# A change to a kernel

A Trainium2 kernel in raw Bass. Each change is traced through the code before it is run; then its result is given, and at the end why.

## The inputs

From the reference program:

~~~python
D_MODEL = 1024
BATCH = 1
SEQ = 256
DEPTH = 2
HEAD_DIM = 64
N_SB_HEADS = 12
SB_WIDTH = N_SB_HEADS * HEAD_DIM
N_MEM_HEADS = 4
MEM_WIDTH = N_MEM_HEADS * HEAD_DIM
MEM_TOKENS = 256
MIX_WIDTH = SB_WIDTH + MEM_WIDTH
POOL_WINDOWS = (2, 4, 8, 16)
N_POOL_GROUPS = len(POOL_WINDOWS)
POOL_WIDTH = SB_WIDTH
POOL_GROUP = POOL_WIDTH // N_POOL_GROUPS
D_FF = -(-8 * D_MODEL // (3 * 256)) * 256
SB_BLOCK = 128
N_A_LAYERS = DEPTH // 2
N_B_LAYERS = DEPTH - N_A_LAYERS
EPS = 1e-6
DEPTH_2 = 1
N_HEADS_A = 8
N_IDX_HEADS = 8
IDX_DIM = 32
TOPK_TOKENS = 256
N_HEADS_B = 8
N_KV_GROUPS_B = 2
HEADS_PER_GROUP = N_HEADS_B // N_KV_GROUPS_B
CMP_BLOCK = 32
CMP_STRIDE = 16
CMP_HIDDEN = 128
SLC_BLOCK = 64
N_SLC_BLOCKS = 16
WINDOW = 512
FORCED_SCORE = 1.0e4
N_BUCKETS = 32
MAX_DISTANCE = 128
D_FF_2 = 4 * D_MODEL
Q_BLOCK_A = 128
Q_BLOCK_B = 64
W_QA = N_HEADS_A * HEAD_DIM
W_KA = HEAD_DIM
W_VA = HEAD_DIM
W_QI = N_IDX_HEADS * IDX_DIM
W_KI = IDX_DIM
W_WI = N_IDX_HEADS
def setup_inputs(seed=0):
    out = dict(first_inputs(seed))
    for name, value in second_inputs(seed + 1).items():
        if name != "x":
            out[name + "_2"] = value
    return out
def setup_inputs(seed=0):
    import zlib
    import numpy as np
    out = dict(_drawn_inputs(seed))
    spreads = {}
    factors = {'mem_norm': 8.0,
     'kv_norm': 2.841,
     'b_norm_mix': 4.897,
     'norm_mix_2': 3.283,
     'cmp_pe_k_2': 8.0,
     'cmp_pe_v_2': 3.078,
     'norm_mlp_2': 3.141,
     'norm_final_2': 2.727}
    for name, (base, spread) in spreads.items():
        noise = np.random.default_rng([zlib.crc32(name.encode()), seed]).standard_normal(out[name].shape)
        drawn = base * np.exp(spread * noise) if base else spread * noise
        out[name] = __import__('jax').numpy.asarray(drawn.astype(out[name].dtype))
    for name, factor in factors.items():
        out[name] = (out[name] * factor).astype(out[name].dtype)
    return out
~~~

## The kernel

This version passes the check below. Parts that the changes do not touch are left out, as marked.

~~~python
from contextlib import ExitStack
import numpy as np
import concourse.bass as bass
from concourse import mybir
S = 256
D = 1024
P = 128
KC = D // P
FF1 = 2816
FF2 = 4096
SB = 768
HD = 64
UNIT = 2048
# ... lines 14 to 26 left out
U0, G0, EMPTIED_BY, PAIR = {}, {}, [], []
_u = 0
for _n, _c, _g, _e in JOBS:
    U0[_n], G0[_n] = _u, len(EMPTIED_BY)
# ... lines 31 to 34 left out
def emptied(g, engine):
    return EMPTIED_BY[:g + 1].count(engine)
# ... lines 37 to 39 left out
NGROW = 8 * len(GAMMAS) + SB // P
# ... lines 41 to 44 left out
A0 = {"mem_a": 0, "mem_b": 4, "nsa": 8, "dsa": 24}
O0 = {"mem_a": 0, "sb": 2, "mem_b": 8, "nsa": 10, "dsa": 14}
def build(nc, A):
# ... lines 48 to 50 left out
    with ctx:
        def sem(name):
            return ctx.enter_context(nc.semaphore(name))
        first = (nc.sbuf_base + 31) // 32 * 32
        plan = {"at": 0}
        def place(name, cols, dt=fp32, at=None):
            if at is None:
                at = plan["at"]
# ... lines 59 to 64 left out
        a_hi = place("a_hi", KC * S, f32r)
        a_lo = place("a_lo", KC * S, f32r)
        m_hi = place("m_hi", KC * S, f32r)
        m_lo = place("m_lo", KC * S, f32r)
        ident = place("ident", P)
        ident_r = place("ident_r", P, f32r)
        gam = place("gam", NGROW + 2)
# ... lines 72 to 77 left out
        kvm = place("kvm", 2 * 2 * 512)
# ... lines 79 to 99 left out
        projA = over("projA", 2 * D)
        memx = over("memx", 2 * D)
        qTA = over("qTA", 512)
        mkTA = over("mkTA", 512)
        poolT = over("poolT", 8 * S)
        poolM = over("poolM", 2 * 4 * S)
        wgrp = over("wgrp", 8 * 192)
        stage = over("stage", 512 + 16)
        gamrow = over("gamrow", P)
        relb = over("relb", 16)
        onehot = over("onehot", 512)
# ... lines 111 to 128 left out
        ps = ctx.enter_context(nc.psum_tensor("ps", [P, 8, 512], fp32))
        L0, TB, OB = 4, 6, 2
        s_raw = [sem(f"raw_loaded{i}") for i in range(NRAW)]
        s_hi, s_lo, s_mm = sem("hi_split"), sem("lo_split"), sem("unit_multiplied")
        s_gact, s_gdve = sem("groups_emptied_act"), sem("groups_emptied_dve")
        s_x, s_mem, s_cst, s_pin, s_out = (sem(n) for n in ("x_loaded", "mem_loaded", "consts_loaded",
                                                                  "pool_loaded", "out_stored"))
        s_tabp, s_tab, s_tabd, s_strip = sem("table_product"), sem("table_copied"), sem("table_stored"), sem("strips_loaded")
# ... lines 137 to 139 left out
        s_dve, s_act = sem("dve_chain"), sem("act_chain")
        s_gfin, s_tin, s_sbc = sem("final_gamma_loaded"), sem("table_inputs_loaded"), sem("sb_consts_loaded")
        s_pool, s_poolc, s_grp = sem("pooled"), sem("pooled_copied"), sem("grouped")
        s_ghi, s_glo = sem("grouped_hi"), sem("grouped_lo")
        s_qk, s_qkc = sem("qk_transposed"), sem("qk_copied")
        s_lg, s_m, s_e, s_p = sem("logits"), sem("row_max"), sem("exps"), sem("probs")
        s_pt, s_ptc, s_pv = sem("probs_transposed"), sem("probsT_copied"), sem("values_mixed")
        s_ohi, s_olo = sem("pair_hi"), sem("pair_lo")
        s_z, s_abs, s_sbe, s_sbl, s_tri, s_wt, s_sbpv = (sem(n) for n in ("sb_scores", "sb_negated", "sb_log1p",
            "sb_softplus", "sb_summed", "sb_weights", "sb_mixed"))
        s_neg, s_qkd, s_ptd = sem("sb_mask_rounded"), sem("qk_copied_dve"), sem("probsT_copied_dve")
# ... lines 151 to 166 left out
        def tok(t, cols, T):
            return t[:, T * cols:(T + 1) * cols]
        def ch(t, c, n=1):
            return t[:, c * S:(c + n) * S]
        def chT(t, c, T):
            return t[:, c * S + T * P:c * S + (T + 1) * P]
        def bank(b, lo=0, hi=512):
            return ps[:, b, lo:hi]
        def pair_banks(q, lo=0, hi=512):
            return ps[:, 2 * q:2 * q + 2, lo:hi]
# ... lines 177 to 182 left out
        memP = {"mem_a": memPA, "mem_b": memPB}
        m_max, m_sum, m_rec = ([tiny[:, 184 + 8 * k + 2 * h:186 + 8 * k + 2 * h] for h in range(4)] for k in range(3))
# ... lines 185 to 198 left out
        x2h, x2l = m_hi[:, 0:960], m_lo[:, 0:960]
        pc_v = pc[:, :].rearrange("p (h n) -> p h n", h=16)[:, :, 0:15]
        def prob_of(p, e, lo, hi):
            return prob[:, 768 * (p % 2) + 384 * e + lo:768 * (p % 2) + 384 * e + hi]
        def probT_of(p, e):
            return (pb, pt)[p % 2][:, 384 * e:384 * e + 384]
        def mem_probs(stage, h, lo=0, hi=512):
            return memP[stage][:, 512 * h + lo:512 * h + hi]
        def mem_probsT(h, lo=0, hi=512):
# ... lines 208 to 213 stand in the diff
        def _(sp):
            sp.dma_start(ident[:, :], A["ident"]).then_inc(s_cst, 16)
            sp.dma_start(gamrow[0:NGROW, :], A["gamma_rows"]).then_inc(s_cst, 16)
            sp.dma_start(x_sb[:, :].rearrange("p (t d) -> p t d", t=2),
                         A["x"].rearrange("(t p) d -> p t d", p=P)).then_inc(s_x, 16)
            def load(us, i, src, n=UNIT):
                if not (isinstance(i, int) and us + 4 * i < NRAW):
                    sp.wait_ge(s_mm, 4 * i + us - NRAW + 1)
                sp.dma_start(ring(raw, us)[:, 0:n], src).then_inc(s_raw[us % NRAW], 16)
            def job(name, lo=0, hi=None):
                for j in range(lo, hi or dict((n, c) for n, c, _, _ in JOBS)[name]):
# ... lines 225 to 230 left out
            sp.dma_start(memx[:, :].rearrange("p (t d) -> p t d", t=2),
                         A["mem"].rearrange("(t p) d -> p t d", p=P)).then_inc(s_mem, 16)
            job("in", 2, 4)
            sp.dma_start(poolM[:, :], A["pool"]).then_inc(s_pin, 16)
            sp.dma_start(wgrp[0:96, :].rearrange("p (c n) -> p c n", c=8),
                         A["a_w_group"].rearrange("g (c p) n -> p (g c) n", p=96)).then_inc(s_pin, 16)
            sp.dma_start(relb[0:32, :], A["rel_bias_2"]).then_inc(s_tin, 16)
            sp.dma_start(onehot[0:33, :], A["onehot"]).then_inc(s_tin, 16)
            for name in ("mem_a", "mem_b", "a_out"):
# ... lines 240 to 254 left out
            for T in range(2):
                sp.wait_ge(s_fin, T + 2)
                sp.dma_start(A["out"][T * P:(T + 1) * P, :], tok(xn, D, T)).then_inc(s_out, 16)
            sp.wait_ge(s_out, 32)
        @block.gpsimd
        def _(pool):
            pool.wait_ge(s_tab, 1)
            pool.dma_start(A["table"], stage[0:16, 0:512]).then_inc(s_tabd, 16)
            pool.wait_ge(s_mm, U0["b_down"] + 1)
            pool.dma_start(gfin[:, :], A["final_norm"].partition_broadcast(P)).then_inc(s_gfin, 16)
            pool.wait_ge(s_mm, U0["b_down"] + 11)
# ... lines 266 to 269 left out
            for n, kv in enumerate(("k", "v")):
                pool.dma_start(per[16 * n:16 * n + 16, :], A[f"cmp_pe_{kv}_2"].rearrange("(j r) d -> j (r d)", r=2))\
                    .then_inc(s_ind, 16)
                pool.dma_start(w2[:, HD * n:HD * n + HD], A[f"cmp_w2_{kv}_2"]).then_inc(s_ind, 16)
            pool.wait_ge(s_mm, U0["down2"] + 1)
            pool.dma_start(gfin[:, :], A["norm_final_2"].partition_broadcast(P)).then_inc(s_gfin, 16)
        @block.scalar
        def _(act):
            A_ = nc.scalar.activation
# ... lines 279 to 283 left out
            def split_hi(us, i=0, n=UNIT):
                act.wait_ge(s_raw[us % NRAW], 16 * (us // NRAW + 1) + 16 * i)
                if not (isinstance(i, int) and us + 4 * i < NRAW):
                    act.wait_ge(s_mm, 4 * i + us - NRAW + 1)
                A_(ring(w_hi, us)[:, 0:n], ring(raw, us)[:, 0:n], ACT.Copy).then_inc(s_hi, 1)
            def split_job(name, n):
                for j in range(n):
                    split_hi(U0[name] + j)
            def squares(name, src, nb):
                for T in range(2):
                    ins = A_(tok(xn, D, T)[:, 512 * nb:512 * nb + 512], tok(src, D, T)[:, 512 * nb:512 * nb + 512],
# ... lines 295 to 297 left out
            def transposed_hi(k, dsts, banks):
                for r in banks:
                    act.wait_ge(s_tp, 4 * k + r + 1)
                    for j in range(2):
                        for g, hi in dsts:
                            c = 2 * r + j
                            src = bank(4 + r, S * j, S * j + S)
                            if g is None:
                                ins = A_(ch(hi, c), src, ACT.Copy)
                            else:
                                ins = A_(ch(hi, c), src, ACT.Copy, scale=gam[:, g + c:g + c + 1])
                    ins.then_inc(s_nhi, 1)
            def enter_norm(norm, prev, set_, dsts, following):
                split_hi(U0[following])
                split_hi(U0[following] + 1)
                transposed_hi(SET[set_], dsts, (0, 1))
                act.wait_ge(s_gdve, emptied(G0[prev], "dve"))
                squares(norm, x_sb, 0)
                transposed_hi(SET[set_], dsts, (2, 3))
                split_hi(U0[following] + 2)
                act.wait_ge(s_gdve, emptied(G0[prev] + 1, "dve"))
                squares(norm, x_sb, 1)
# ... lines 320 to 337 stand in the diff
            A_(gam[:, 0:NGROW], bank(0, 0, NGROW), ACT.Copy).then_inc(s_gam, 1)
            act.wait_ge(s_gam, 1)
            def presplit(name):
                for j in range(2):
                    split_hi(U0[name] + j)
            def rest(name, n):
                for j in range(2, n):
                    split_hi(U0[name] + j)
            def empty_group(g, view, norm, func=ACT.Copy, hi=512):
                act.wait_ge(s_rst, NORM["mix2" if norm == "front" else norm] + 1)
                for T in range(2):
                    ins = A_(view[:, T], bank(2 * PAIR[g] + T, 0, hi), func, scale=rst[norm][:, T:T + 1])
                ins.then_inc(s_gact, 1)
            def both(t, cols, lo, n=512):
                return t[:, 0:2 * cols].rearrange("p (t n) -> p t n", t=2)[:, :, lo:lo + n]
            k_x, k_m = SET["a_mix"], SET["mem"]
            to_a, to_m = [(GCOL["a_norm_mix"], a_hi)], [(GCOL["mem_norm"], m_hi)]
            transposed_hi(k_x, to_a, range(3))
            split_hi(U0["in"])
            transposed_hi(k_x, to_a, (3,))
            split_hi(U0["in"] + 1)
# ... lines 359 to 362 left out
            split_hi(U0["in"] + 2)
            transposed_hi(k_m, to_m, (1,))
            split_hi(U0["in"] + 3)
            transposed_hi(k_m, to_m, (2,))
            split_hi(U0["mem_a"])
            transposed_hi(k_m, to_m, (3,))
            def empty_wide(name, dst, units, norm, then):
                act.wait_ge(s_mm, U0[name] + units)
                empty_group(G0[name], both(dst, D, 0), norm)
                split_hi(then)
                empty_group(G0[name] + 1, both(dst, D, 512), norm)
            empty_wide("in", projA, 4, "a_mix", U0["mem_a"] + 1)
            act.wait_ge(s_mem, 16)
            act.wait_ge(s_rst, 1)
            squares("mem", memx, 0)
            squares("mem", memx, 1)
            presplit("mem_b")
            act.wait_ge(s_mm, U0["mem_a"] + 2)
            empty_group(G0["mem_a"], both(kvm[:, 0:1024], 512, 0), "mem")
# ... lines 382 to 408 stand in the diff
                def body(bs, i, last=False, final=False, entry=False):
                    b_of = bs + 2 * i
                    if not last:
                        for q in range(1 if entry else 0, 1 if final else 2):
                            split_hi(U0[name] + 2 * bs + 2 + q, i)
                        if entry:
                            act.wait_ge(s_rst, NORM[norm] + 1)
                        act.wait_ge(s_mm, U0[name] + 2 * bs + 2 + 4 * i)
                        if not isinstance(b_of, int) or b_of >= 2:
                            act.wait_ge(s_gdve, emptied(G0[name] - 1, "dve") + b_of - 1)
                        for T in range(2):
                            g0 = 1024 * (bs % 2) + 256 * T
                            ins = A_(mlp_a[:, g0:g0 + 256], bank(2 * PAIR[G0[name] + bs] + T, 0, 256), ACT.Sigmoid,
                                     scale=rst[norm][:, T:T + 1])
                        ins.then_inc(s_sg, 1)
                        if final:
                            split_hi(U0[name] + 2 * bs + 3)
                    if last or not isinstance(b_of, int) or b_of >= 1:
                        b = bs - 1
                        act.wait_ge(s_ht, done + b + 1 + 2 * i)
                        A_(h_hi[:, bass.ds(512 * b + 1024 * i, 512)], bank(4 + b % 2), ACT.Copy).then_inc(s_hhi, 1)
# ... lines 430 to 436 left out
            enter_norm("a_ffn", "a_out", "a_ffn", [(GCOL["a_norm_ffn"], a_hi)], "a_gu")
# ... lines 438 to 440 left out
            for j in range(2, 10):
                split_hi(U0["a_down"] + j)
            split_hi(U0["a_down"] + 10)
            enter_norm("b_mix", "a_down", "b_mix", [(GCOL["kv_norm"], a_hi), (GCOL["b_norm_mix"], m_hi)], "kv")
            for b in range(3):
# ... lines 446 to 449 left out
                act.wait_ge(s_mm, U0["kv"] + 2 * b + 2)
# ... lines 451 to 462 left out
            A_(sb_neg_r[:, :], sb_neg, ACT.Copy).then_inc(s_neg, 1)
            q_copy(6, ch(qTB, 0, 2), 4, HD ** -0.5)
            act.wait_ge(s_mm, U0["q"] + 4)
            empty_group(G0["q"] + 1, both(qB, D, 512), "b_mix")
            def sb_softplus(p):
                powered = []
                for e in range(2):
# ... lines 470 to 472 left out
                    A_(v, v, ACT.Exp).then_inc(s_act, 1)
                    powered.append(chain[0])
                for e in range(2):
                    act.wait_ge(s_act, powered[e])
                    v = sb_half(sbE, p, e)
                    A_(v, v, ACT.Ln, bias=1.0).then_inc(s_sbe, 1)
            def sb_weights(p):
# ... lines 480 to 482 left out
                A_(sbW[:, 768 * (p % 2):768 * (p % 2) + 768].rearrange("p (z n) -> p z n", z=2),
                   ps[:, SB_BANK[p % 3]:SB_BANK[p % 3] + 2, 0:384], ACT.Exp).then_inc(s_wt, 1)
# ... lines 485 to 492 left out
            mem_exps("mem_b", 0)
            sb_weights(5)
            mem_exps("mem_b", 1)
            sb_hi(4)
            mem_exps("mem_b", 2)
            mem_copy("mem_b", 0)
            sb_hi(5)
            mem_exps("mem_b", 3)
# ... lines 501 to 513 left out
            for b in range(5):
                us = U0["front"] + 2 * b + 2
# ... lines 516 to 523 left out
                act.wait_ge(s_mm, min(us, U0["cmp"]))
                n = 512 if b < 4 else 192
                empty_group(G0["front"] + b, both(front, W_FRONT, 512 * b, n), "front", hi=n)
            act.wait_ge(s_gact, emptied(G0["front_rest"], "act"))
            A_(gb.rearrange("p (t n) -> p t n", t=2), both(front, W_FRONT, C_GB, 24), ACT.Sigmoid).then_inc(s_gb, 1)
            act.preload_act_table(ACT.Exp)
            act.wait_ge(s_peT, 1)
            A_(peT, bank(6, 0, 32), ACT.Copy).then_inc(s_pec, 1)
            act.wait_ge(s_x2p, 1)
            A_(x2h, pb[:, 0:960], ACT.Copy).then_inc(s_x2h, 1)
# ... lines 534 to 536 left out
            def index_relu(h):
# ... lines 538 to 540 left out
                A_(pt[:, 512 * (h % 2):512 * (h % 2) + 512], bank(L0 + h % 2), ACT.Relu).then_inc(s_rl, 1)
# ... lines 542 to 544 left out
            A_(gth, ga2, ACT.Tanh).then_inc(s_tanh, 1)
# ... lines 546 to 549 left out
            A_(vcmp, bank(7, 0, 128), ACT.Copy).then_inc(s_cmpc, 1)
            for h in range(4, 8):
                index_relu(h)
            def gate_block(b):
                act.wait_ge(s_mm, U0["gates"] + 2 * b + 2)
                empty_group(G0["gates"] + b, both(gates, 2 * D, 512 * b), "front")
            act.wait_ge(s_clm, 1)
            A_(pc_v, pc_v, ACT.Exp).then_inc(s_cex, 1)
            split_hi(U0["gates"] + 2)
            act.wait_ge(s_cpt, 1)
            A_(pct[:, :], bank(7), ACT.Copy).then_inc(s_cptc, 1)
            gate_block(0)
            n, a0 = len(CAUSAL_PAIRS), A0["nsa"]
            for p in range(n + 3):
                if 2 <= p < n + 2:
                    act.wait_ge(s_pv, a0 + 2 * p - 6)
                    for e in range(2):
                        act.wait_ge(s_pt, a0 + 2 * p - 3 + e)
                        A_(probT_of(p - 2, e), bank(TB + e, 0, 384), ACT.Copy).then_inc(s_ptc, 1)
                if p < n:
                    for e in range(2):
# ... lines 571 to 576 left out
                        ins.then_inc(s_e, 1)
# ... lines 578 to 583 left out
            act.wait_ge(s_gact, emptied(G0["gates"] + 3, "act"))
            for n in range(2):
                v = both(gates, 2 * D, D * n, D)
                A_(v, v, ACT.Sigmoid).then_inc(s_sig, 1)
# ... lines 588 to 594 left out
            def up2(bs, i, last=False, final=False, entry=False):
                b_of = bs + 2 * i
                if not last:
# ... lines 598 to 601 left out
                    act.wait_ge(s_mm, U0["up2"] + 2 * bs + 2 + 4 * i)
                    if not isinstance(b_of, int) or b_of >= 2:
                        act.wait_ge(s_hb, b_of - 1)
                    for T in range(2):
                        r0 = 1024 * (bs % 2) + 512 * T
                        ins = A_(mlp_a[:, r0:r0 + 512], bank(2 * PAIR[G0["up2"] + bs] + T), ACT.Relu,
                                 scale=rst["mlp2"][:, T:T + 1])
                    ins.then_inc(s_gact, 1)
# ... lines 610 to 626 left out
            for nb in range(2):
                act.wait_ge(s_gdve, emptied(G0["down2"] + nb, "dve"))
                squares("final2", x_sb, nb)
        @block.vector
        def _(dve):
            V = nc.vector
            chain = [0]
            def link(ins):
                chain[0] += 1
                ins.then_inc(s_dve, 1)
                dve.wait_ge(s_dve, chain[0])
            def split_lo(us, i=0, n=UNIT):
                dve.wait_ge(s_hi, us + 1 + 4 * i)
                V.tensor_tensor(ring(w_lo, us)[:, 0:n], ring(raw, us)[:, 0:n],
                                ring(w_hi, us)[:, 0:n].bitcast(fp32), ALU.subtract).then_inc(s_lo, 1)
            def presplit(name):
                for j in range(2):
                    split_lo(U0[name] + j)
# ... lines 645 to 647 left out
            def inverse_rms(name):
# ... lines 649 to 654 left out
                for step in range(3):
                    link(V.tensor_tensor(t1, y, y, ALU.mult))
                    link(V.scalar_tensor_tensor(t1, t1, -0.5, var, ALU.mult, ALU.mult))
                    ins = V.scalar_tensor_tensor(y, t1, 1.5, y, ALU.add, ALU.mult)
# ... lines 659 to 661 left out
            def transposed_lo(k, dsts, banks):
                for r in banks:
                    dve.wait_ge(s_nhi, 4 * k + r + 1)
                    for j in range(2):
                        for g, hi, lo in dsts:
                            c = 2 * r + j
                            src, h = bank(4 + r, S * j, S * j + S), ch(hi, c).bitcast(fp32)
                            if g is None:
                                ins = V.tensor_tensor(ch(lo, c), src, h, ALU.subtract)
                            else:
                                ins = V.scalar_tensor_tensor(ch(lo, c), src, gam[:, g + c:g + c + 1], h,
                                                             ALU.mult, ALU.subtract)
                    ins.then_inc(s_nlo, 1)
            def half_done(name, nb, units):
                if nb == 0:
                    dve.wait_ge(s_half, HALF[name] + 1)
                else:
                    dve.wait_ge(s_mm, U0[name] + units)
            def add_to_x(name, units, nb):
                half_done(name, nb, units)
                v = x_sb[:, :].rearrange("p (t n) -> p t n", t=2)[:, :, 512 * nb:512 * nb + 512]
                V.tensor_tensor(v, v, pair_banks(PAIR[G0[name] + nb]), ALU.add).then_inc(s_gdve, 1)
            def enter_norm(norm, prev, units, set_, dsts, following):
                split_lo(U0[following])
                add_to_x(prev, units, 0)
                transposed_lo(SET[set_], dsts, (0,))
                add_to_x(prev, units, 1)
                transposed_lo(SET[set_], dsts, (1,))
                split_lo(U0[following] + 1)
# ... lines 691 to 700 stand in the diff
                ins.then_inc(s_dve, 1)
# ... lines 702 to 708 stand in the diff
                link(V.reciprocal(m_rec[h], m_sum[h]))
                for T in range(2):
                    v = mem_probs(stage, h, S * T, S * T + S)
                    ins = V.tensor_scalar(v, v, m_rec[h][:, T:T + 1], None, ALU.mult)
# ... lines 713 to 721 stand in the diff
            link(V.memset(pc[:, :], 0.0))
            dve.wait_ge(s_gam, 1)
            g1, g2 = GCOL["norm_mix_2"], GCOL["final_norm"]
            V.tensor_tensor(gam[:, g1:g1 + 8], gam[:, g1:g1 + 8], gam[:, g2:g2 + 8], ALU.mult).then_inc(s_dve, 1)
            chain[0] += 1
            k_x, k_m = SET["a_mix"], SET["mem"]
            to_a, to_m = [(GCOL["a_norm_mix"], a_hi, a_lo)], [(GCOL["mem_norm"], m_hi, m_lo)]
            transposed_lo(k_x, to_a, range(3))
            split_lo(U0["in"])
# ... lines 731 to 733 left out
            transposed_lo(k_m, to_m, (0,))
            split_lo(U0["in"] + 2)
            transposed_lo(k_m, to_m, (1,))
            split_lo(U0["in"] + 3)
            transposed_lo(k_m, to_m, (2,))
            split_lo(U0["mem_a"])
            transposed_lo(k_m, to_m, (3,))
            split_lo(U0["mem_a"] + 1)
# ... lines 742 to 762 stand in the diff
            def gated_dve(name, done, norm):
                def body(bs, i, last=False, final=False, entry=False):
                    b_of = bs + 2 * i
                    if not last:
                        for q in range(1 if entry else 0, 1 if final else 2):
                            split_lo(U0[name] + 2 * bs + 2 + q, i)
                        dve.wait_ge(s_sg, done + b_of + 1)
                        q = PAIR[G0[name] + bs]
                        g, h = (t[:, 1024 * (bs % 2):1024 * (bs % 2) + 512] for t in (mlp_a, mlp_b))
                        def times(dst, lo, sem_):
# ... lines 773 to 776 left out
                            ins.then_inc(sem_, 1)
# ... lines 778 to 808 left out
            def q_copy(k, dst, b):
                dve.wait_ge(s_qk, k + 1)
                V.tensor_scalar(dst, bank(b), HD ** -0.5, None, ALU.mult).then_inc(s_qkd, 1)
# ... lines 812 to 818 left out
            def sb_plus(p):
                for e in range(2):
# ... lines 821 to 823 left out
                    V.scalar_tensor_tensor(sb_half(sbL, p, e), bank(SB_BANK[p % 3] + e, 0, 384), 0.0,
                                           sb_half(sbE, p, e), ALU.max, ALU.add).then_inc(s_sbl, 1)
# ... lines 826 to 858 left out
            def final_rows(name, dst, load_no, sem_):
# ... lines 860 to 891 left out
            dve.wait_ge(s_mm, U0["cmp"] + 2)
# ... lines 893 to 922 left out
            for T in range(2):
                for odd in range(2):
                    v = pc[:, 256 * T:256 * T + 256].rearrange("p (h z n) -> p h z n", h=4, z=2)[:, :, odd, 0:15]
                    at = (8 + odd) * 384 + 224 + 128 * T
# ... lines 927 to 949 left out
            def top_taken(found):
                dve.wait_ge(s_dve, found)
# ... lines 952 to 954 left out
            for p in range(n + 3):
# ... lines 956 to 968 left out
                for k in range(TOP_STEPS.get(p, 0)):
                    if replaced:
                        dve.wait_ge(s_dve, replaced)
# ... lines 972 to 978 left out
                if p < n:
                    inverted = []
                    for e in range(2):
                        dve.wait_ge(s_e, a0 + 2 * p + e + 1)
                        inverted.append(marked(V.reciprocal(rrec[e], rsum[e])))
                    for e in range(2):
                        dve.wait_ge(s_dve, inverted[e])
# ... lines 986 to 997 left out
                if p == max(TOP_STEPS):
                    dve.wait_ge(s_dve, replaced)
# ... lines 1000 to 1004 left out
            dve.wait_ge(s_mm, U0["branch_a"] + 2)
            dve.wait_ge(s_sig, 1)
            for nb in range(2):
                v = gv[:, :, 512 * nb:512 * nb + 512]
                V.tensor_tensor(v, v, pair_banks(PAIR[G0["branch_a"] + nb]), ALU.mult).then_inc(s_gdve, 1)
# ... lines 1010 to 1012 left out
            for nb in range(2):
# ... lines 1014 to 1016 left out
                V.tensor_tensor(vb, vb, pair_banks(PAIR[G0["branch_b"] + nb]), ALU.mult).then_inc(s_gdve, 1)
                dve.wait_ge(s_gdve, emptied(G0["branch_b"] + nb, "dve"))
                V.tensor_tensor(va, va, vb, ALU.add).then_inc(s_mx, 1)
# ... lines 1020 to 1024 left out
            def up2(bs, i, last=False, final=False, entry=False):
                b_of = bs + 2 * i
                if not last:
                    for q in range(1 if entry else 0, 1 if final else 2):
                        split_lo(U0["up2"] + 2 * bs + 2 + q, i)
                    dve.wait_ge(s_gact, emptied(G0["up2"] - 1, "act") + b_of + 1)
# ... lines 1031 to 1057 left out
        def _(pe):
            MM = nc.tensor.matmul
            def group_free(g):
                before = [h for h in range(g) if PAIR[h] == PAIR[g]]
                if before:
                    e = EMPTIED_BY[before[-1]]
                    pe.wait_ge(s_gact if e == "act" else s_gdve, emptied(before[-1], e))
            def mult_pieces(us, pieces, parts, first, last, before=None, need=None):
                wp = [ring(t, us) for t in (w_hi, w_lo)]
                for n, (c, b, wd, off) in enumerate(pieces):
                    if before and n in before:
                        before[n]()
                    if need:
                        need(c)
                    for pn, (ap_, wp_) in enumerate(PASSES):
                        for T in range(2):
                            ins = MM(ps[:, b + T, 0:wd], chT(parts[ap_], c, T), wp[wp_][:, off:off + wd],
                                     start=(c == first and pn == 0), stop=(c == last and pn == 2))
                return ins
            def block_unit(us, i, q, g, parts, wd=512, nk=4, before=None, need=None):
                pe.wait_ge(s_lo, us + 1 + 4 * i)
                mult_pieces(us, [(nk * q + k, 2 * PAIR[g], wd, wd * k) for k in range(nk)], parts, 0, KC - 1,
                            before, need).then_inc(s_mm, 1)
            def wide_job(name, n, parts, c0=0, before=None, need=None, tail=None, between=None):
# ... lines 1082 to 1088 left out
                if between:
                    pe.wait_ge(s_lo, U0[name] + 1)
# ... lines 1091 to 1093 left out
                    columns(0, 1).then_inc(s_mm, 1)
# ... lines 1095 to 1102 left out
                for j in range(first_j, last_j):
                    us = U0[name] + j
                    pe.wait_ge(s_lo, us + 1)
# ... lines 1106 to 1110 left out
                    if j == n - 1 and name in HALF:
# ... lines 1112 to 1115 left out
                        columns(j, 1, (1,)).then_inc(s_mm, 1)
                    else:
                        mult_pieces(us, pieces, parts, *lim, before=calls, need=need)\
                            .then_inc(s_mm, 1)
                if last_j < n:
                    pe.wait_ge(s_lo, U0[name] + n - 1)
                    columns(n - 2, 0)
                    columns(n - 2, 1, (0,))
                    pe.wait_ge(s_lo, U0[name] + n)
                    columns(n - 1, 0).then_inc(s_half, 1)
                    columns(n - 2, 1, (1,)).then_inc(s_mm, 1)
# ... lines 1127 to 1129 left out
                    columns(n - 1, 1, (1,)).then_inc(s_mm, 1)
            def block_job(name, n, parts, before=None, need=None):
                for b in range(n):
                    group_free(G0[name] + b)
                    for q in range(2):
                        block_unit(U0[name] + 2 * b + q, 0, q, G0[name] + b, parts,
                                   before=before if b + q == 0 else None, need=need if b == 0 else None)
            def normed(set_):
                seen = set()
                def need(c):
# ... lines 1140 to 1151 left out
            def x_flips(prev, nb):
                def call():
                    pe.wait_ge(s_gdve, emptied(G0[prev] + nb, "dve"))
                    flips(lambda T: tok(x_sb, D, T), (2 * nb, 2 * nb + 1))
                return call
            MH, AH, HH = (m_hi, m_lo), (a_hi, a_lo), (h_hi, h_lo)
# ... lines 1158 to 1160 left out
            flips(lambda T: tok(x_sb, D, T), range(4))
            pe.wait_ge(s_gam, 1)
            def mem_flip(r):
                def call():
                    pe.wait_ge(s_mem, 16)
                    pe.wait_ge(s_nlo, 4 * SET["a_mix"] + r + 1)
                    flips(lambda T: tok(memx, D, T), (r,))
                return call
            wide_job("in", 4, AH, before={r: {3: mem_flip(r)} for r in range(4)}, need=normed("a_mix"))
            block_job("mem_a", 1, MH, need=normed("mem"))
            pe.wait_ge(s_pin, 32)
            pe.wait_ge(s_gact, emptied(G0["in"] + 1, "act"))
            for r in range(4):
                for c in (2 * r, 2 * r + 1):
                    o = S * (c % 2)
                    for T in range(2):
                        m0 = 1024 * T + S * (c // 2)
# ... lines 1178 to 1190 stand in the diff
                    n = min(P * c + P, 192 * g + 192) - at
# ... lines 1192 to 1198 stand in the diff
            def two_chunks(b, src):
                for c in range(2):
                    for T in range(2):
                        ins = nc.tensor.transpose(bank(b, S * c + P * T, S * c + P * T + P), src(c, T), ident[:, :])
# ... lines 1203 to 1224 stand in the diff
                    for M in range(2):
# ... lines 1226 to 1232 stand in the diff
                o = O0[stage] + p
                if o >= 2:
                    pe.wait_ge(s_olo, o - 1)
                pe.wait_ge(s_ptc, A0[stage] // 2 + p + 1)
                pe.wait_ge(s_ptd, A0[stage] // 2 + p + 1)
# ... lines 1238 to 1258 stand in the diff
                    b_of = bs + 2 * i
                    if isinstance(b_of, int):
                        group_free(G0[name] + bs)
                    else:
                        pe.wait_ge(s_gdve, emptied(G0[name] - 1, "dve") + b_of - 1)
                    start = isinstance(b_of, int) and bs == 0
                    for q in range(2):
                        block_unit(U0[name] + 2 * bs + q, i, q, G0[name] + bs, AH,
                                   before={2: x_flips(prev, 1)} if start and q == 0 else None,
                                   need=need if start else None)
                def flip(bs, i, bound=False):
                    b_of = bs + 2 * i
                    pe.wait_ge(s_gdve, emptied(G0[name] - 1, "dve") + b_of + 1)
# ... lines 1272 to 1291 left out
            a_last_flip = gated_pe("a_gu", 0, "a_ffn", "a_out")
# ... lines 1293 to 1298 left out
            def b_round(r, after):
                def call():
                    pe.wait_ge(s_gact, after)
# ... lines 1302 to 1337 left out
            def sb_values(p):
                o = O0["sb"] + p
                pe.wait_ge(s_wt, p + 1)
                pe.wait_ge(s_olo, o - 1)
                outs = [ps[64 * e:64 * e + 64, OB + o % 2, 0:S] for e in range(2)]
                for e in range(2):
                    v0 = SB + HD * (2 * p + e)
                    MM(outs[e], tok(kvB, 2 * SB, 0)[:, v0:v0 + HD], sb_half(sbW, p, e, 0, 256), start=True, stop=False)
                for e in range(2):
                    v0 = SB + HD * (2 * p + e)
# ... lines 1348 to 1376 left out
            pe.wait_ge(s_olo, O0["nsa"])
# ... lines 1378 to 1383 left out
            pe.wait_ge(s_gact, emptied(G0["front_rest"], "act"))
# ... lines 1385 to 1396 left out
            for r in range(8):
# ... lines 1398 to 1410 left out
                else:
                    c0 = (C_KS, C_KW)[r - 6]
                    flip64(b, 0, c0)
                    flip64(b, S, c0 + HD).then_inc(s_qk, 1)
            pe.wait_ge(s_x2, 1)
            pe.wait_ge(s_qkc, 15)
            for n in range(2):
                us = U0["cmp"] + n
                pe.wait_ge(s_lo, us + 1)
# ... lines 1420 to 1425 left out
                ins.then_inc(s_mm, 1)
# ... lines 1427 to 1466 left out
            def gate_piece(n):
                u, k = 2 + n // 4, n % 4
                us, g = U0["gates"] + u, G0["gates"] + u // 2
                if n % 8 == 0:
                    group_free(g)
                if k == 0:
                    pe.wait_ge(s_lo, us + 1)
                ins = mult_pieces(us, [(4 * (u % 2) + k, 2 * PAIR[g], 512, 512 * k)], AH, 0, KC - 1)
                if k == 3:
                    ins.then_inc(s_mm, 1)
# ... lines 1477 to 1494 left out
            def pair_transposes(p):
                pe.wait_ge(s_ptc, a0 + 2 * p - 4)
# ... lines 1497 to 1502 left out
            def pair_values(p):
                u = CAUSAL_PAIRS[p]
                o, v = u["out"], [tok(front, W_FRONT, T)[:, u["v"]:u["v"] + HD] for T in range(2)]
                pe.wait_ge(s_ptc, a0 + 2 * p - 2)
                if u["first"]:
                    pe.wait_ge(s_olo, o - 1)
# ... lines 1509 to 1517 left out
                for e in range(2):
                    MM(outs[e][:, P:S], v[1], probT_of(p, e)[:, S:S + P], start=False, stop=u["last"])\
                        .then_inc(s_pv, 1)
# ... lines 1521 to 1536 left out
            pe.wait_ge(s_olo, O0["dsa"] + 4)
# ... lines 1538 to 1543 left out
            wide_job("branch_b", 2, MH, c0=4, tail=mix_flips(0))
            wide_job("out2", 4, AH, before={0: {2: mix_flips(1)}}, need=normed("branches"), tail=x_flips("out2", 0))
            up_need = normed("mlp2")
            def up_mult(bs, i):
                b_of = bs + 2 * i
                if isinstance(b_of, int):
                    group_free(G0["up2"] + bs)
                else:
                    pe.wait_ge(s_gact, emptied(G0["up2"] - 1, "act") + b_of - 1)
                start = isinstance(b_of, int) and bs == 0
                for q in range(2):
                    block_unit(U0["up2"] + 2 * bs + q, i, q, G0["up2"] + bs, AH,
                               before={2: x_flips("out2", 1)} if start and q == 0 else None,
                               need=up_need if start else None)
# ... lines 1558 to 1567 left out
                ins.then_inc(s_ht, 1)
            up_mult(0, 0)
            up_mult(1, 0)
            up_flip(0, 0)
            with pe.Fori(0, 3) as i:
                up_mult(2, i)
                up_flip(1, i)
                up_mult(3, i)
                up_flip(2, i)
# ... lines 1577 to 1583 stand in the diff
    for h, branches in enumerate(heads):
        for n, b in enumerate(branches):
            end = h % 2 == 1 and n == len(branches) - 1
            out.append({"bias": None, "sel": False, "gate": None, "cmp": False, "head": h, "first": n == 0,
                        "last": n == len(branches) - 1, "pair": (o0 + h // 2, h % 2 == 0 and n == 0),
                        "end": (o0 + h // 2, chunk0 + h // 2) if end else None, **b})
    return out
KEYS = ((0, 128), (256, 512))
CAUSAL_PAIRS = []
for _h in range(0, 8, 2):
    _out = O0["nsa"] + _h // 2
    CAUSAL_PAIRS += [
        {"head": _h, "bias": 8 + _h, "gate": 8 + _h, "sel": False, "cmp": True, "q": 4, "k": 12 + _h // 4,
         "v": C_VS + HD * (_h // 4), "out": _out, "first": True, "last": False, "end": None},
        {"head": _h, "bias": 8 + _h, "gate": 16 + _h, "sel": False, "cmp": False, "q": 4, "k": 14 + _h // 4,
         "v": C_VW + HD * (_h // 4), "out": _out, "first": False, "last": True, "end": (_out, 4 + _h // 2)}]
for _h in range(0, 8, 2):
    _out = O0["dsa"] + _h // 2
    CAUSAL_PAIRS.append({"head": _h, "bias": _h, "gate": None, "sel": True, "cmp": False, "q": 0, "k": 10, "v": C_VA,
                         "out": _out, "first": True, "last": True, "end": (_out, _h // 2)})
# ... lines 1604 to 1607 left out
def _constants():
# ... lines 1609 to 1626 left out
    onehot = np.zeros((33, 512), np.float32)
# ... lines 1628 to 1674 left out
~~~

## The check

Each version is built for the chip and then run in the instruction-level simulator with its race detector on. The run must end, and the outputs must be finite and agree with the reference within bounds. A version can fail by a data race, a semaphore race, a deadlock, NaN or inf, wrong values, a read of memory that it has not written, or a refusal by the build. The simulator fills memory that was never written with NaN and refuses most reads of bytes that still belong to an earlier tile.

## Change 1, to the kernel above

~~~diff
--- before.py
+++ after.py
@@ -208,6 +208,8 @@
             return (pb, pt)[h // 2][:, 512 * (h % 2) + lo:512 * (h % 2) + hi]
         def sb_half(t, p, e, lo=0, hi=384):
             return t[:, 768 * (p % 2) + 384 * e + lo:768 * (p % 2) + 384 * e + hi]
+        def out_bank(o):
+            return MEM_OUT[o] if o in MEM_OUT else 2 + o % 2
         block = ctx.enter_context(nc.Block())
         PASSES = ((0, 0), (0, 1), (1, 0))
         @block.sync
@@ -320,18 +322,18 @@
             def mem_exps(stage, h):
                 act.wait_ge(s_m, A0[stage] + h + 1)
                 for T in range(2):
-                    ins = A_(mem_probs(stage, h, S * T, S * T + S), bank(MEM_L[h // 2] + h % 2, S * T, S * T + S), ACT.Exp,
+                    ins = A_(mem_probs(stage, h, S * T, S * T + S), bank(MEM_L[stage][h // 2] + h % 2, S * T, S * T + S), ACT.Exp,
                              bias=m_max[h][:, T:T + 1], accum_out=m_sum[h][:, T:T + 1])
                 ins.then_inc(s_e, 1)
             def mem_copy(stage, p):
                 act.wait_ge(s_pt, A0[stage] + 2 * p + 1)
-                A_(mem_probsT(2 * p), bank(MEM_T[p]), ACT.Copy).then_inc(s_ptc, 1)
+                A_(mem_probsT(2 * p), bank(MEM_T[stage][p]), ACT.Copy).then_inc(s_ptc, 1)
             def mem_hi(stage, p):
-                pair_hi((O0[stage] + p, 6 + p), s_pv, A0[stage] + 2 * p + 2)
-            def pair_hi(end, sem_, val):
+                pair_hi((O0[stage] + p, 6 + p), s_pv, A0[stage] + 2 * p + 2, a_hi if stage == "mem_a" else m_hi)
+            def pair_hi(end, sem_, val, into=m_hi):
                 o, c = end
                 act.wait_ge(sem_, val)
-                A_(ch(m_hi, c), bank(OB + o % 2, 0, S), ACT.Copy).then_inc(s_ohi, 1)
+                A_(ch(into, c), bank(out_bank(o), 0, S), ACT.Copy).then_inc(s_ohi, 1)
             act.wait_ge(s_cst, 32)
             A_(ident_r[:, :], ident[:, :], ACT.Copy).then_inc(s_idr, 1)
             act.wait_ge(s_gamT, 1)
@@ -382,27 +384,34 @@
             for r in range(4):
                 act.wait_ge(s_pool, r + 1)
                 A_(poolT[0:96, 512 * r:512 * r + 512], ps[0:96, 4 + r, :], ACT.Copy).then_inc(s_poolc, 1)
-            act.wait_ge(s_mm, U0["mem_b"] + 2)
-            empty_group(G0["mem_b"], both(kvm[:, 1024:2048], 512, 0), "mem")
-            presplit("a_out")
-            for c in range(6):
+            def grouped_hi(c):
                 act.wait_ge(s_grp, c + 1)
                 g = 8 * len(GAMMAS) + c
-                A_(ch(m_hi, c), bank(c % 4, 0, S), ACT.Copy, scale=gam[:, g:g + 1]).then_inc(s_ghi, 1)
+                A_(ch(a_hi, c), bank(c % 2, 0, S), ACT.Copy, scale=gam[:, g:g + 1]).then_inc(s_ghi, 1)
             def q_copy(k, dst, b, scale):
                 act.wait_ge(s_qk, k + 1)
                 A_(dst, bank(b), ACT.Copy, scale=scale).then_inc(s_qkc, 1)
+            q_copy(0, qTA[:, :], 4, HD ** -0.5)
+            q_copy(1, mkTA[:, :], 5, 1.0)
+            split_hi(U0["a_out"])
             act.wait_ge(s_tabp, 1)
             A_(stage[0:16, 0:512], ps[0:16, 6, 0:512], ACT.Copy).then_inc(s_tab, 1)
-            q_copy(0, qTA[:, :], 4, HD ** -0.5)
-            q_copy(1, mkTA[:, :], 5, 1.0)
+            grouped_hi(0)
+            split_hi(U0["a_out"] + 1)
+            grouped_hi(1)
             mem_exps("mem_a", 0)
             mem_exps("mem_a", 1)
+            grouped_hi(2)
             mem_exps("mem_a", 2)
+            grouped_hi(3)
+            mem_exps("mem_a", 3)
             mem_copy("mem_a", 0)
-            mem_exps("mem_a", 3)
+            grouped_hi(4)
             mem_copy("mem_a", 1)
+            grouped_hi(5)
             mem_hi("mem_a", 0)
+            act.wait_ge(s_mm, U0["mem_b"] + 2)
+            empty_group(G0["mem_b"], both(kvm[:, 1024:2048], 512, 0), "mem")
             mem_hi("mem_a", 1)
             rest("a_out", 4)
             def gated_act(name, done, norm):
@@ -691,10 +700,10 @@
                 transposed_lo(SET[set_], dsts, (2, 3))
                 split_lo(U0[following] + 2)
                 inverse_rms(norm).then_inc(s_rst, 1)
-            def pair_lo(end):
+            def pair_lo(end, hi=m_hi, lo=m_lo):
                 o, c = end
                 dve.wait_ge(s_ohi, o + 1)
-                V.tensor_tensor(ch(m_lo, c), bank(OB + o % 2, 0, S), ch(m_hi, c).bitcast(fp32),
+                V.tensor_tensor(ch(lo, c), bank(out_bank(o), 0, S), ch(hi, c).bitcast(fp32),
                                 ALU.subtract).then_inc(s_olo, 1)
             def marked(ins):
                 chain[0] += 1
@@ -702,7 +711,7 @@
                 return chain[0]
             def mem_max(stage, h):
                 dve.wait_ge(s_lg, A0[stage] + h + 1)
-                V.tensor_reduce(m_max[h], bank(MEM_L[h // 2] + h % 2).rearrange("p (t n) -> p t n", t=2),
+                V.tensor_reduce(m_max[h], bank(MEM_L[stage][h // 2] + h % 2).rearrange("p (t n) -> p t n", t=2),
                                 AX.X, ALU.max, negate=True).then_inc(s_m, 1)
             def mem_norm(stage, h):
                 dve.wait_ge(s_e, A0[stage] + h + 1)
@@ -713,9 +722,9 @@
                 ins.then_inc(s_p, 1)
             def mem_copy(stage, p):
                 dve.wait_ge(s_pt, A0[stage] + 2 * p + 2)
-                V.tensor_copy(mem_probsT(2 * p + 1), bank(MEM_T[p] + 1)).then_inc(s_ptd, 1)
+                V.tensor_copy(mem_probsT(2 * p + 1), bank(MEM_T[stage][p] + 1)).then_inc(s_ptd, 1)
             def mem_lo(stage, p):
-                pair_lo((O0[stage] + p, 6 + p))
+                pair_lo((O0[stage] + p, 6 + p), *((a_hi, a_lo) if stage == "mem_a" else (m_hi, m_lo)))
             V.memset(relb[32:33, :], NEG).then_inc(s_dve, 1)
             V.memset(cw[:, 60:80], 0.0).then_inc(s_dve, 1)
             chain[0] += 2
@@ -742,21 +751,27 @@
             inverse_rms("mem").then_inc(s_rst, 1)
             presplit("mem_b")
             presplit("a_out")
-            for c in range(6):
+            def grouped_lo(c):
                 dve.wait_ge(s_ghi, c + 1)
                 g = 8 * len(GAMMAS) + c
-                V.scalar_tensor_tensor(ch(m_lo, c), bank(c % 4, 0, S), gam[:, g:g + 1], ch(m_hi, c).bitcast(fp32),
+                V.scalar_tensor_tensor(ch(a_lo, c), bank(c % 2, 0, S), gam[:, g:g + 1], ch(a_hi, c).bitcast(fp32),
                                        ALU.mult, ALU.subtract).then_inc(s_glo, 1)
+            grouped_lo(0)
+            grouped_lo(1)
             mem_max("mem_a", 0)
             mem_max("mem_a", 1)
             mem_max("mem_a", 2)
             mem_norm("mem_a", 0)
             mem_max("mem_a", 3)
             mem_norm("mem_a", 1)
+            grouped_lo(2)
             mem_norm("mem_a", 2)
+            grouped_lo(3)
+            mem_norm("mem_a", 3)
             mem_copy("mem_a", 0)
-            mem_norm("mem_a", 3)
+            grouped_lo(4)
             mem_copy("mem_a", 1)
+            grouped_lo(5)
             mem_lo("mem_a", 0)
             mem_lo("mem_a", 1)
             rest("a_out", 4)
@@ -1178,13 +1193,20 @@
                         ins = MM(ps[0:96, 4 + r, o + P * T:o + S], tok(projA, D, T)[:, 96 * c:96 * c + 96],
                                  poolM[:, m0 + P * T:m0 + S], start=(T == 0), stop=(T == 1))
                 ins.then_inc(s_pool, 1)
-            block_job("mem_b", 1, MH)
-            pe.wait_ge(s_gact, emptied(G0["mem_b"], "act"))
-            for c in range(6):
+            def memory_piece(n):
+                us = U0["mem_b"] + n // 4
+                if n == 0:
+                    group_free(G0["mem_b"])
+                if n % 4 == 0:
+                    pe.wait_ge(s_lo, us + 1)
+                ins = mult_pieces(us, [(n, 2 * PAIR[G0["mem_b"]], 512, 512 * (n % 4))], MH, 0, KC - 1)
+                if n % 4 == 3:
+                    ins.then_inc(s_mm, 1)
+            def grouped(c):
                 if c == 0:
                     pe.wait_ge(s_poolc, 4)
-                if c >= 4:
-                    pe.wait_ge(s_glo, c - 3)
+                if c >= 2:
+                    pe.wait_ge(s_glo, c - 1)
                 at = P * c
                 while at < P * c + P:
                     g = at // 192
@@ -1192,7 +1214,7 @@
                     for cc in range(2):
                         k = 2 * g + cc
                         p0 = at - P * c
-                        ins = MM(ps[p0:p0 + n, c % 4, 0:S], wgrp[0:96, 192 * k + at - 192 * g:192 * k + at - 192 * g + n],
+                        ins = MM(ps[p0:p0 + n, c % 2, 0:S], wgrp[0:96, 192 * k + at - 192 * g:192 * k + at - 192 * g + n],
                                  poolT[0:96, S * k:S * k + S], start=(cc == 0), stop=(cc == 1))
                     at += n
                 ins.then_inc(s_grp, 1)
@@ -1203,22 +1225,17 @@
                 ins.then_inc(s_qk, 1)
             def mem_keys(l):
                 return lambda c, T: kvm[:, 1024 * l + 512 * T + P * c:1024 * l + 512 * T + P * c + P]
-            pe.wait_ge(s_tin, 32)
-            pe.wait_ge(s_dve, 3)
-            MM(ps[0:16, 6, 0:512], relb[0:33, :], onehot[0:33, :], start=True, stop=True).then_inc(s_tabp, 1)
-            two_chunks(4, lambda c, T: tok(projA, D, T)[:, SB + P * c:SB + P * c + P])
-            two_chunks(5, mem_keys(0))
             def mem_logits(stage, p, qT, mkT):
                 for T in range(2):
                     for e in range(2):
                         r = slice(64 * e, 64 * e + 64)
-                        ins = MM(bank(MEM_L[p] + e, S * T, S * T + S), qT[r, S * p + P * T:S * p + P * T + P],
+                        ins = MM(bank(MEM_L[stage][p] + e, S * T, S * T + S), qT[r, S * p + P * T:S * p + P * T + P],
                                  mkT[r, S * p:S * p + S], start=True, stop=True)
                         if T:
                             ins.then_inc(s_lg, 1)
             def mem_transposes(stage, p):
                 if p:
-                    pe.wait_ge(s_e, A0[stage] + 2)
+                    pe.wait_ge(s_e, A0[stage] + 4 if stage == "mem_a" else A0[stage] + 2)
                 for e in range(2):
                     h = 2 * p + e
                     pe.wait_ge(s_p, A0[stage] + h + 1)
@@ -1226,7 +1243,7 @@
                         for T in range(2):
                             o = S * M + P * T
                             lo = S * T + P * M
-                            ins = nc.tensor.transpose(bank(MEM_T[p] + e, o, o + P), mem_probs(stage, h, lo, lo + P),
+                            ins = nc.tensor.transpose(bank(MEM_T[stage][p] + e, o, o + P), mem_probs(stage, h, lo, lo + P),
                                                       ident[:, :])
                     ins.then_inc(s_pt, 1)
             def mem_values(stage, l, p):
@@ -1238,21 +1255,47 @@
                 for M in range(2):
                     for e in range(2):
                         v0 = 1024 * l + 512 * M + 256 + HD * (2 * p + e)
-                        ins = MM(ps[64 * e:64 * e + 64, OB + o % 2, 0:S], kvm[:, v0:v0 + HD],
+                        ins = MM(ps[64 * e:64 * e + 64, out_bank(o), 0:S], kvm[:, v0:v0 + HD],
                                  mem_probsT(2 * p + e, S * M, S * M + S), start=(M == 0), stop=(M == 1))
                         if M:
                             ins.then_inc(s_pv, 1)
+            memory_piece(0)
+            pe.wait_ge(s_poolc, 1)
+            two_chunks(4, lambda c, T: tok(projA, D, T)[:, SB + P * c:SB + P * c + P])
+            pe.wait_ge(s_poolc, 2)
+            pe.wait_ge(s_gact, emptied(G0["mem_a"], "act"))
+            two_chunks(5, mem_keys(0))
+            memory_piece(1)
+            pe.wait_ge(s_tin, 32)
+            pe.wait_ge(s_dve, 3)
+            pe.wait_ge(s_poolc, 3)
+            MM(ps[0:16, 6, 0:512], relb[0:33, :], onehot[0:33, :], start=True, stop=True).then_inc(s_tabp, 1)
+            grouped(0)
+            memory_piece(2)
+            grouped(1)
             pe.wait_ge(s_qkc, 2)
-            pe.wait_ge(s_glo, 6)
             pe.wait_ge(s_tab, 1)
             mem_logits("mem_a", 0, qTA, mkTA)
             mem_logits("mem_a", 1, qTA, mkTA)
+            memory_piece(3)
+            grouped(2)
+            memory_piece(4)
+            grouped(3)
+            memory_piece(5)
             mem_transposes("mem_a", 0)
+            grouped(4)
+            memory_piece(6)
             mem_values("mem_a", 0, 0)
             mem_transposes("mem_a", 1)
+            grouped(5)
+            memory_piece(7)
             mem_values("mem_a", 0, 1)
-            pe.wait_ge(s_olo, 2)
-            wide_job("a_out", 4, MH, tail=x_flips("a_out", 0))
+            there = set()
+            def mixed_a(c):
+                if c not in there:
+                    there.add(c)
+                    pe.wait_ge(*((s_glo, c + 1) if c < 6 else (s_olo, c - 5)))
+            wide_job("a_out", 4, AH, need=mixed_a, tail=x_flips("a_out", 0))
             def gated_pe(name, done, set_, prev):
                 need = normed(set_)
                 def mult(bs, i):
@@ -1577,7 +1620,10 @@
             wide_job("down2", 16, HH, need=lambda c: pe.wait_ge(s_hlo, 22 + c // 4 + 1),
                      between=lambda: up_flip(7, 0))
 B_ROUNDS = [("k", 0), ("k", 2), ("k", 4), ("m", 0), ("q", 0), ("q", 2), ("q", 4), ("q", 6)]
-SB_BANK, MEM_L, MEM_T = (6, 0, 4), (6, 0), (4, 6)
+SB_BANK = (6, 0, 4)
+MEM_L = {"mem_a": (6, 4), "mem_b": (6, 0)}
+MEM_T = {"mem_a": (6, 4), "mem_b": (4, 6)}
+MEM_OUT = {0: 6, 1: 4}
 CAUSAL = ((0, 128), (128, 384))
 def units_of(o0, chunk0, heads):
     out = []
~~~

### Trace

1. The diff, in order.
- `out_bank(o)` is added: bank 6 for output 0, bank 4 for output 1, otherwise 2 + o%2.
- ACT helpers index `MEM_L[stage]` and `MEM_T[stage]`; `pair_hi` takes a target, `a_hi` for mem_a.
- The ACT sequence becomes q_copy, the first `a_out` split, table copy, then `grouped_hi(c)` (banks c%2 to `a_hi`) interleaved with the second `a_out` split and mem_a's softmax; emptying mem_b moves near the end.
- DVE gets the matching `pair_lo`, `mem_max`, `mem_copy`, and `grouped_lo` into `a_lo`, interleaved.
- PE: mem_b is cut into eight `memory_piece`s; `grouped` uses banks 0 and 1 with a wait `s_glo >= c-1` from c=2; `mem_transposes` p=1 waits for `s_e` 4.
- PE: the waits `s_glo, 6` and `s_olo, 2` in front of `a_out` go; `need=mixed_a` replaces them, and the job reads AH.
- Constants: mem_a logits and transposes on (6, 4), mem_b unchanged, `MEM_OUT = {0: 6, 1: 4}`.

2. Is mem_b still summed correctly? Piece n uses chunk n, offset 512*(n%4), start only at chunk 0 of pass 0 and stop at chunk 7. Pieces 0 to 3 use the first unit, 4 to 7 the second; `s_mm` rises after pieces 3 and 7. That matches the former `block_unit`. A first_mm matmul clears a whole bank x quadrant, so mem_b must not share a bank with `grouped`. The PAIR table is left out. Pool occupies banks 4 to 7 right after mem_a without waiting for any emptying of mem_a, and the old `grouped` used banks 0 to 3 after waiting for mem_b's emptying; pair 1 (banks 2, 3) for mem_b is the reading that fits these lines. The groups are then apart.

3. Are banks 4 to 7 free at each new use? Transposes into 4 wait for `s_poolc` 1, into 5 for `s_poolc` 2, and the table product into 6 for `s_poolc` 3. Bank 7 is first rewritten by head 1's logits, after `grouped(0)` waited for `s_poolc` 4. Logits into 4 and 5 come after `s_qkc` 2, into 6 after `s_tab` 1. These close.

4. Softmax on (6, 4). Head 0's transpose overwrites bank 6 after `s_p` 1, which DVE gives after `s_e` 1, itself after the maximum; head 1 likewise with `s_p` 2. For p=1 there are `s_e` 4 and `s_p` 3 and 4. `mem_values` p=0 writes bank 6 after `s_ptc` 1, the copy of that very bank; p=1 writes bank 4 after `s_ptc` 2. All ordered. For mem_b, outputs 8 and 9 give banks 2 and 3, as OB did.

5. Can the new order deadlock? `grouped(2)` needs `s_glo` 1 and `grouped(3)` needs 2, both at the head of the DVE list. `grouped_hi(2)` on ACT stands after exps 1; PE reaches `grouped(2)` after the logits and piece 3, so it comes. DVE's `grouped_lo(2)` waits for `s_ghi` 3; norms 2 and 3 need exps 2 and 3, which follow `grouped_hi(2)` and `grouped_hi(3)`. `grouped(4)` needs `s_glo` 3, `grouped(5)` needs 4, which DVE gives before `mem_copy` 0. `mem_transposes` 1 needs `s_p` 4, given by norm 3, before the copy. `split_hi` of the first two `a_out` units waits only for mem_a's units when the ring is four deep, as the 4*i stride implies. No cycle.

6. Are `a_hi` and `a_lo` free? The last reader is "in", ended on PE before any `s_grp`. `grouped_hi` waits for `s_grp`, and `grouped_lo` for `s_ghi`. Mem_b's pieces read `m_hi` and `m_lo`, which mem_a no longer writes. Chunks 6 and 7 come through `s_olo` 1 and 2 in `mixed_a`. The data dependency is complete: chunk c needs `s_glo` c+1.

7. The removed wait `s_glo, 6` also covered PSUM. Do the `a_out` matmuls overwrite a bank that `grouped` results still occupy? `a_out` has two groups (`add_to_x` with nb 0 and 1), accumulating while `x_flips` fills banks 4 upward, so its groups lie in pairs 0 and 1: banks 0 to 3. With UNIT 2048 and 1024 columns, unit 0 holds chunks 0 and 1 for both groups. So chunk 0 already writes both banks of pair 0, `ps[:, b + T, 0:wd]` with T=0 and 1, that is banks 0 and 1.

8. Who last reads them? `grouped_hi(4)` and `grouped_lo(4)` read bank 0, `grouped_hi(5)` and `grouped_lo(5)` bank 1. What does PE wait for before chunk 0? `mem_values("mem_a", 0, 1)` waits for `s_ptc` 2 and `s_ptd` 2. On ACT `mem_copy` 1 follows `grouped_hi(4)`; on DVE it follows `grouped_lo(4)`. Both queues are FIFO, so bank 0 is covered. But `grouped_lo(5)` stands after DVE's `mem_copy("mem_a", 1)`, so `s_ptd` 2 says nothing about it. `mixed_a(0)` asks for `s_glo` 1 only; 6 is asked for at chunk 5, in unit 2.

9. Does something else close it? `group_free` knows only job groups: pair 0's predecessor is mem_a, long emptied; pair 1's is mem_b. Mem_b's emptying on ACT follows `grouped_hi(5)` and `mem_hi` 0, so at best ACT's read of bank 1 is ordered. From `grouped_hi(5)` to that emptying ACT waits for `s_pv` 2, `s_mm` and an old `s_rst`, none of which DVE raises after `grouped_lo(5)`. The `s_lo` needed for units 0 and 1 comes from DVE's `presplit("a_out")`, before all `grouped_lo`. So no printed wait orders DVE's read of bank 1 before PE's first `a_out` write there. Part of `wide_job` is left out; its shown arguments carry no such wait.

10. What happens there? The Trainium skill's PSUM page says the chip neither arbitrates nor stalls when TensorE writes and VectorE reads one bank and quadrant; it raises a collision and the reader gets wrong data. The usual timing would let `grouped_lo(5)` finish first, since mem_b's emptying takes time, but that is not an order.

11. The remaining tail: after `s_half`, `a_out` still reads chunks 5 to 7 of `a_hi`, while the next norm's first flips write only chunks 0 to 3. Chunks 4 to 7 come from `x_flips` 1, queued on PE later. This closes.

12. Weighing: softmax banks, mem_b sums, chunk data and progress hold. The one open place is bank 1 between `grouped_lo(5)` on DVE and the first `a_out` matmuls on PE, left open when `s_glo, 6` became a per-chunk wait. Values would probably come out right, so the forecast is a data race reported by the detector; the hidden part of `wide_job` and the hidden PAIR table are the remaining doubt.

Verdict before the run: it fails with a data race (chance of passing: 17 in 100).

### Result

The version failed with a data race.

~~~text
PsumBankConflict: PSUM bank conflict (core 0): Activation READ(ps) and the earlier PE WRITE(ps) both use PSUM bank 1, partitions 0-31, and nothing orders them: the earlier instruction is PE instruction #302 and engine Activation is only synchronized with PE instructions through #288.
Prior Instruction I-3464 :  PE Matmult out=[dt.float32@ps_set+512:[[4096, 128], [1, 512]]] in=[dt.float32r@w_lo_49_set:[[8192, 128], [1, 512]], dt.float32r@a_hi_53_set+128:[[2048, 128], [1, 128]]] start_tensor_calc=False stop_tensor_calc=False tile_size=(128, 128) tile_position=(0, 0) 
Current Instruction I-611 : ACT Activation wait:S[grouped]>=6 out=[dt.float32r@a_hi_53_set+1280:[[2048, 128], [1, 256]]] in=[dt.float32@ps_set+512:[[4096, 128], [1, 256]], 0, dt.float32@gam_59_set+77:[[80, 128], [1, 1]], 0] func=ActivationFunctionType.Copy  update:S[grouped_hi]++1
~~~

## Trying a fix

Steps 7 to 9 found this hole, though step 9 leaned towards ACT being ordered. PE #302 is a_out's chunk 0, T=1, `w_lo` pass into bank 1; ACT's read is `grouped_hi(5)` (1280 = 5*256), synchronized only through #288. PE must await `s_glo` 6, which covers both readers.

~~~diff
--- before.py
+++ after.py
@@ -1291,4 +1291,5 @@
             memory_piece(7)
             mem_values("mem_a", 0, 1)
+            pe.wait_ge(s_glo, 6)
             there = set()
             def mixed_a(c):
~~~

`grouped_lo(5)` waits for `s_ghi` 6, so `s_glo` 6 puts both reads of bank 1 before the first a_out matmul. No cycle arises: ACT and DVE need only `grouped(5)` and the second transposes, which PE issues earlier. Chunks 6 and 7 keep their `s_olo` waits. The remaining risk is banks 2 and 3: with mem_b's direct emptying wait gone, they likely rest on `group_free` inside the left-out part of `wide_job`. A pass is expected. Chance of passing: 86 in 100.

The patched version passed the check.

The pass confirms that one wait for `s_glo` 6 cures the fault in the simulator, without a deadlock; the patched version was not run on a chip. Bank 1 is written at chunk 0, so the order is needed. It gives up starting `a_out` while grouped chunks are still being emptied, and leaves the `s_glo` waits in `mixed_a` redundant. That banks 2 and 3 rest on `group_free` remains a guess at left-out lines of `wide_job`.

## Why change 1 failed

The deciding rule is in the Trainium skill's PSUM page: two engines on one bank and quadrant need a semaphore between them. The starting kernel had one, since PE waited for `s_glo, 6` before its mem_a logits, and hence before `a_out`. A chip would be at risk too, since it does not arbitrate and the reader can get wrong data; the failing version was not run there.

The trace in hindsight. The forecast of a data race was right, and steps 7 and 8 decided it. The trace named the DVE read, while the message names ACT's; the DVE read is open by the same lines but was not reported.

Step 9 hedged with "at best ACT's read of bank 1 is ordered", through mem_b's emptying. The message says that nothing orders it, so no `group_free` call in the hidden part of `wide_job` made PE wait for that emptying before the write.

Step 10's "usual timing would let `grouped_lo(5)` finish first" was a guess, and the message speaks against it. It calls PE's write the earlier one, so in the simulator's order that write came before `grouped_hi(5)`, for which `grouped_lo(5)` waits. Step 12's "Values would probably come out right" loses its ground with it.

Steps 2 and 7 inferred the pairs from other lines, because the PAIR table is left out; the message confirms only bank 1 for `a_out`. Step 5 rested on an unseen ring depth. The pass of the patched version settles the doubt about a deadlock in the simulator.

To carry over. When a single wait before a matmul job is split into per-chunk waits, check whether the old wait also freed the PSUM banks that the job writes before the last of the new waits, for every engine still reading them.
